# A change to a kernel

A Trainium2 kernel in Tile. Each change is traced through the code before it is run; then its result is given, and at the end why.

## The inputs

From the reference program:

~~~python
D_MODEL = 1024
BATCH = 1
SEQ = 1024
DEPTH = 1
DEC_BATCH = 8
DEC_SEQ = 1
PAST_LEN = 2048
PAGE_SIZE = 128
WINDOWS = (128, 512, 2048)
DILATIONS = (1, 4, 16)
N_GROUPS = 3
H_G = 8
DH_A = 64
A_GROUP = H_G * DH_A
A_QKV = N_GROUPS * A_GROUP
Q_BLOCK = 128
NH_B = 4
DK_B = 256
B_WIDTH = NH_B * DK_B
CONV_B = 4
MLSTM_CHUNK = 64
D_FF = 2816
CONV_F = 3
NUM_BUCKETS = 32
MAX_DISTANCE = 2048
RMS_EPS = 1e-6
IN_SIZES = (A_QKV, A_QKV, A_QKV, B_WIDTH, B_WIDTH, B_WIDTH, B_WIDTH, NH_B, NH_B, D_MODEL, D_MODEL)
IN_COLS = 3 * A_QKV + 4 * B_WIDTH + 2 * NH_B + 2 * D_MODEL
kernel_name = 'dilated_attn_mlstm_gated_hybrid_step'
_drawn_inputs = setup_inputs
def setup_inputs(seed: int = 0) -> dict:
    key = jax.random.key(seed)
    ks = jax.random.split(key, 32)
    f32 = jnp.float32
    def nrm(i, shape, scale):
        return scale * jax.random.normal(ks[i], shape, f32)
    lens = [min(w, PAST_LEN) for w in WINDOWS]
    i_bias = nrm(20, (DEPTH, NH_B), 0.1)
    f_bias = jnp.linspace(3.0, 6.0, NH_B, dtype=f32)[None, :] + nrm(21, (DEPTH, NH_B), 0.1)
    return {
        'x_prompt': nrm(0, (BATCH, SEQ, D_MODEL), 1.0),
        'x_sample': nrm(1, (DEC_BATCH, DEC_SEQ, D_MODEL), 1.0),
        'cache_kv_w128': nrm(2, (DEPTH, DEC_BATCH, lens[0], 2, H_G, DH_A), 1.0),
        'cache_kv_w512': nrm(3, (DEPTH, DEC_BATCH, lens[1], 2, H_G, DH_A), 1.0),
        'cache_kv_w2048': nrm(4, (DEPTH, DEC_BATCH, lens[2], 2, H_G, DH_A), 1.0),
        'state_mlstm_conv': nrm(5, (DEPTH, DEC_BATCH, CONV_B - 1, 2 * B_WIDTH), 1.0),
        'state_mlstm_C': nrm(6, (DEPTH, DEC_BATCH, NH_B, DK_B, DK_B), 0.1),
        'state_mlstm_n': nrm(7, (DEPTH, DEC_BATCH, NH_B, DK_B), 0.1),
        'state_mlstm_m': nrm(8, (DEPTH, DEC_BATCH, NH_B), 1.0),
        'state_ffn_conv': nrm(9, (DEPTH, DEC_BATCH, CONV_F - 1, 2 * D_FF), 1.0),
        'rel_bias': nrm(10, (NUM_BUCKETS, N_GROUPS * H_G), 0.2),
        'norm1_g': 1.0 + nrm(11, (DEPTH, D_MODEL), 0.02),
        'w_in': nrm(12, (DEPTH, D_MODEL, IN_COLS), D_MODEL ** -0.5),
        'mconv_w': nrm(13, (DEPTH, CONV_B, 2 * B_WIDTH), CONV_B ** -0.5),
        'mconv_b': nrm(14, (DEPTH, 2 * B_WIDTH), 0.02),
        'mgate_b': jnp.stack([i_bias, f_bias], axis=1),
        'w_pa': nrm(15, (DEPTH, A_GROUP, D_MODEL), A_GROUP ** -0.5),
        'w_pb': nrm(16, (DEPTH, B_WIDTH, D_MODEL), B_WIDTH ** -0.5),
        'w_o': nrm(17, (DEPTH, D_MODEL, D_MODEL), D_MODEL ** -0.5),
        'norm2_g': 1.0 + nrm(18, (DEPTH, D_MODEL), 0.02),
        'w_up': nrm(19, (DEPTH, D_MODEL, 2 * D_FF), D_MODEL ** -0.5),
        'fconv_w': nrm(22, (DEPTH, CONV_F, 2 * D_FF), CONV_F ** -0.5),
        'fconv_b': nrm(23, (DEPTH, 2 * D_FF), 0.02),
        'w_down': nrm(24, (DEPTH, D_FF, D_MODEL), D_FF ** -0.5),
        'final_norm_g': 1.0 + nrm(25, (D_MODEL,), 0.02),
    }
def setup_inputs(seed=0):
    import zlib
    import numpy as np
    out = dict(_drawn_inputs(seed))
    spreads = {}
    factors = {'rel_bias': 3.809, 'norm2_g': 2.885, 'fconv_b': 3.689, 'final_norm_g': 2.805}
    for name, (base, spread) in spreads.items():
        noise = np.random.default_rng([zlib.crc32(name.encode()), seed]).standard_normal(out[name].shape)
        drawn = base * np.exp(spread * noise) if base else spread * noise
        out[name] = jnp.asarray(drawn.astype(out[name].dtype))
    for name, factor in factors.items():
        out[name] = (out[name] * factor).astype(out[name].dtype)
    return out
~~~

## The kernel

This version passes the check below. Parts that the changes do not touch are left out, as marked.

~~~python
from contextlib import ExitStack
import math
import concourse.bass as bass
import concourse.tile as tile
from concourse import mybir
from concourse._compat import with_exitstack
F32 = mybir.dt.float32
F32R = mybir.dt.float32r
ACTF = mybir.ActivationFunctionType
ALU = mybir.AluOpType
AX = mybir.AxisListType
S = 1024
NB = 8
T = S + NB
DM = 1024
# ... lines 16 to 21 left out
CQB, CKB, CVB, COB, CIF, CGA, CGB = 4608, 5632, 6656, 7680, 8704, 8712, 9736
DFF = 2816
NFF = DFF // 128
# ... lines 25 to 41 left out
):
# ... lines 43 to 48 left out
    dram = ctx.enter_context(tc.tile_pool(name="dram", bufs=1, space=bass.MemoryType.DRAM))
    const = ctx.enter_context(tc.tile_pool(name="const", bufs=1))
# ... lines 51 to 53 left out
    c2 = ap_stack.enter_context(tc.tile_pool(name="c2", bufs=1, reuse_waits="tile"))
    ap_ = ap_stack.enter_context(tc.tile_pool(name="ap", bufs=NA, reuse_waits="tile"))
    class Phase:
# ... lines 57 to 59 left out
        def next(self):
            self.close()
            self.stack = ExitStack()
            self.pool = self.stack.enter_context(tc.tile_pool(name=f"wk{self.n}", bufs=3, reuse_waits="tile"))
            self.n += 1
# ... lines 65 to 68 left out
        def tile(self, *a, **k):
            return self.pool.tile(*a, **k)
    wk = Phase()
    wk.next()
    pp = ctx.enter_context(tc.tile_pool(name="pp", bufs=3, space=bass.MemoryType.PSUM))
    px = ctx.enter_context(tc.tile_pool(name="px", bufs=5, space=bass.MemoryType.PSUM))
    def A(name, cols=T, dt=F32):
        return ap_.tile([128, cols], dt, tag="A", name=name)
# ... lines 77 to 79 left out
    def X(name):
        return px.tile([128, 512], F32, tag="x", name=name)
    def dma_w(out, in_):
        nc.sync.dma_start(out=out, in_=in_)
    def dma_in(out, in_):
        nc.gpsimd.dma_start(out=out, in_=in_)
    def dma_out(out, in_):
        nc.gpsimd.dma_start(out=out, in_=in_)
    in_order = tc.keep_in_program_order
    vec_d = dram.tile([24, 384], F32, name="vec_d")
    rep_d = [dram.tile([n, 128, 384], F32, name=f"rep_d{i}") for i, n in enumerate((2, 6, 8, 8))]
    gate_d = dram.tile([8, S], F32, name="gate_d")
    gates_d = dram.tile([8, NB], F32, name="gates_d")
    mprow_d = dram.tile([32, 2], F32, name="mprow_d")
    mprev_d = dram.tile([4, 8], F32, name="mprev_d")
    mx_d = dram.tile([32, 128], F32, name="mx_d")
    dec_d = dram.tile([32, 1], F32, name="dec_d")
    scs_d = dram.tile([32, 3], F32, name="scs_d")
    ss = const.tile([128, 16], F32, name="ss")
    ident = const.tile([128, 128], F32, name="ident")
    maskT = c2.tile([128, 128], F32, name="maskT")
# ... lines 101 to 103 left out
    def load_x(i):
        xn[i] = A(f"xn{i}")
# ... lines 106 to 111 left out
    gbc = A("gbc")
    dma_w(gbc[:, 0:DM], _bcast(norm1_g, 0, [[0, 128], [1, DM]]))
    dma_w(ident, cst[:, 0:128])
# ... lines 115 to 131 left out
    def split_w(raw, k, m, pin=False):
        if pin and pin == "A":
            hi, lo = A("whi", 1024, F32R), A("wlo", 1024, F32R)
# ... lines 135 to 140 left out
    def split(raw, hi, lo, n, pin=False):
        a = nc.scalar.copy(hi[:, 0:n], raw[:, 0:n])
        b = nc.vector.tensor_tensor(out=lo[:, 0:n], in0=raw[:, 0:n], in1=hi[:, 0:n].bitcast(F32), op=ALU.subtract)
        if pin:
            in_order(a)
            in_order(b)
# ... lines 147 to 159 left out
        ps = X("ppx") if wide and ci else pp.tile([128, 512], F32, tag="pp", name="pp")
# ... lines 161 to 166 left out
    junk = [A("junk0"), A("junk1")]
    hT = acts_kt
    o = in_order
    rst = [wk.tile([128, 4], F32, tag="rst", name="rst", bufs=9) for _ in range(9)]
# ... lines 171 to 186 left out
    def norm1_c(i):
# ... lines 188 to 190 left out
        for k0 in (0, 4):
            ps = X("pxt")
            for k in range(4):
                nc.tensor.transpose(ps[:, k * 128:k * 128 + n], xn[i][0:n, (k0 + k) * 128:(k0 + k + 1) * 128], ident[0:n, 0:n])
            pv = ps.rearrange("p (k t) -> p k t", t=128)[:, :, 0:n]
            hi, lo = act_hi[:, k0:k0 + 4, t0:t0 + n], act_lo[:, k0:k0 + 4, t0:t0 + n]
            o(nc.scalar.copy(hi, pv))
            parts.append((lo, pv, hi))
        return parts
    def norm1_d(parts):
        for lo, pv, hi in parts:
            o(nc.vector.tensor_tensor(out=lo, in0=pv, in1=hi.bitcast(F32), op=ALU.subtract))
# ... lines 203 to 205 left out
    raws.append(raw_w(w_in2[:, AQ:AQ + 128]))
    raws.append(raw_w(w_in2[:, 2 * AQ:2 * AQ + 128]))
# ... lines 208 to 210 left out
    rb = c2.tile([33, 24], F32, name="rb")
    dma_w(rb[0:32, :], rel_bias)
    nc.vector.memset(rb[32:33, :], 1.0)
    ohA = [A("oh"), A("oh")]
# ... lines 215 to 218 left out
    for i in range(9):
# ... lines 220 to 225 left out
        if i in (1, 2, 3):
            first_w.append(split_w(*raws[len(first_w)], pin="A" if i == 3 else True))
    e4 = const.tile([128, 32], F32, name="e4")
    nc.vector.tensor_reduce(out=e4, in_=ident.rearrange("p (c i) -> p i c", c=4), axis=AX.X, op=ALU.add)
# ... lines 230 to 232 left out
    nc.tensor.transpose(pg[:, 0:8], g2row, ident[0:8, 0:8])
    gT = const.tile([128, 8], F32, name="gT")
    nc.vector.tensor_copy(gT, pg[:, 0:8])
    wk.next()
    def wt(shape, name):
        return wk.tile(shape, F32, tag=name, name=name, bufs=1)
    for g in range(3):
        oh = ohA[g // 2][0:33, (g % 2) * 384:(g % 2 + 1) * 384]
        pv = X("pv")
        nc.tensor.matmul(pv[0:8, 0:384], rb[:, g * 8:(g + 1) * 8], oh, start=True, stop=True)
        if g % 2 == 0:
            vecs = A("vec")
        vec = vecs[0:8, (g % 2) * 384:(g % 2 + 1) * 384]
        nc.vector.tensor_copy(vec, pv[0:8, 0:384])
# ... lines 247 to 253 left out
    nc.vector.tensor_copy(rbx, rb.rearrange("k (i h) -> k i h", h=2).unsqueeze(2).to_broadcast([33, 12, 8, 2]))
    pz = wt([128, 3, 256], "pz")
    nc.gpsimd.memset(pz, 0.0)
    qk16 = wt([128, 3, 8, 2], "qk16")
    nc.gpsimd.memset(qk16, 0.0)
    pd = wt([16, 3, 32], "pd")
    nc.gpsimd.memset(pd, 0.0)
    smp = wt([128, 4, 3, 3, 8], "smp")
    stn_d = [dram.tile([S, 12], F32, name=f"stn_d{p}") for p in range(4)]
# ... lines 263 to 268 stand in the diff
    class Unit:
        def __init__(self, pair, g, st):
            self.pair, self.g, self.st = pair, g, st
        def steps(self):
            pair, g = self.pair, self.g
            d = DIL[g]
            self.qkv = [A("qT"), A("kT"), A("vT")]
            evacs = []
            for kind, dst in enumerate(self.qkv):
                def evac(ci, t0, n, ps, kind=kind, dst=dst):
                    npm = min(n, S - t0)
                    if g == 0:
                        dv, sv = dst[:, t0:t0 + npm], ps[:, 0:npm]
                    else:
                        dv = dst[:, 0:S].rearrange("p (r u) -> p r u", r=d)[:, :, t0 // d:(t0 + npm) // d]
                        sv = ps[:, 0:npm].rearrange("p (u r) -> p r u", r=d)
                    if kind == 0:
                        nc.scalar.mul(dv, sv, -0.125)
                    elif kind == 1:
                        nc.scalar.copy(dv, sv)
                    else:
                        nc.vector.tensor_copy(dv, sv)
                    if npm < n:
                        if kind == 0:
                            nc.vector.tensor_scalar(out=smp[:, pair, kind, g, :], in0=ps[:, npm:n], scalar1=-0.125, scalar2=None, op0=ALU.mult)
                        else:
                            nc.vector.tensor_copy(smp[:, pair, kind, g, :], ps[:, npm:n])
                evacs.append(evac)
            if pair == 0 and g == 0:
                for ci in range(len(CHUNKS)):
                    for k in range(3):
                        proj_chunk(first_w[k], hT, evacs[k], ci)
                        yield
            else:
                for kind, evac in enumerate(evacs):
                    col = kind * AQ + g * 512 + pair * 128
                    w = load_w(w_in2[:, col:col + 128])
                    for ci in range(len(CHUNKS)):
                        proj_chunk(w, hT, evac, ci)
                        yield
            attn_tiles(self)
        def slots(self):
            return attn_slots(self)
    def attn_tiles(un):
        pair, g = un.pair, un.g
        qT, kT, vT = un.qkv
        vn = A("vn")
        kn = A("kn")
        keep = ((7,), (1, 3, 5, 7), tuple(range(8)))[g]
        for src, dst, blks in ((vT, vn, tuple(range(8))), (kT, kn, keep)):
            for b0 in range(0, len(blks), 4):
                bl = blks[b0:b0 + 4]
                pt = X("ptr")
                for i, b in enumerate(bl):
                    nc.tensor.transpose(pt[:, i * 128:(i + 1) * 128], src[:, b * 128:(b + 1) * 128], ident)
# ... lines 324 to 331 left out
                else:
                    nc.scalar.copy(dv, sv)
        for kv, src in ((0, kn), (1, vn)):
# ... lines 335 to 337 left out
            elif g == 1:
# ... lines 339 to 344 left out
        for hd in range(2):
            gh = g * 8 + pair * 2 + hd
# ... lines 347 to 354 left out
            bias.append(bt)
        un.vn, un.bias = vn, bias
    def attn_slots(un):
# ... lines 358 to 364 stand in the diff
            prev = (g == 0 and b > 0) or (g == 1 and b % 2 == 1)
            nk = 2 if prev else 1
            return nk, b - (nk - 1)
        G = 4 if g == 2 else 2
        groups = [range(b, b + G) for b in range(0, 8, G)]
        def chained(ms):
            for m in ms:
                in_order(m)
        def stage_s(bs):
            ss_ = [X("s"), X("s")]
            at, c = {}, 0
            for b in bs:
                at[b] = c
                c += span(b)[0] * 128
            def matmuls():
                for b in bs:
                    nk, k0 = span(b)
                    kw = nk * 128
                    for hd in range(2):
                        pr = slice(hd * 64, (hd + 1) * 64)
                        yield nc.tensor.matmul(ss_[hd][:, at[b]:at[b] + kw], qT[pr, b * 128:(b + 1) * 128], kT[pr, k0 * 128:k0 * 128 + kw], start=True, stop=True)
            chained(matmuls())
            for b in bs:
                kw = span(b)[0] * 128
                for hd in range(2):
                    sb = wk.tile([128, 256], F32, tag="sb", name="sb", bufs=8)
                    cm = (g * 8 + b) * 4 + hd
                    cl = (g * 8 + b) * 4 + 2 + hd
                    nc.vector.tensor_tensor_reduce(
                        out=sb[:, 0:kw], in0=ss_[hd][:, at[b]:at[b] + kw], in1=bias[hd][:, 256 - kw:256], scale=1.0, scalar=3e38,
                        op0=ALU.add, op1=ALU.min, accum_out=st[:, cm:cm + 1],
                    )
                    nc.scalar.activation(out=sb[:, 0:kw], in_=sb[:, 0:kw], func=ACTF.Exp, scale=-1.0, bias=st[:, cm:cm + 1], accum_out=st[:, cl:cl + 1])
                    live[(b, hd)] = sb
        def stage_t(bs):
            work = [(b, hd, i) for b in bs for hd in range(2) for i in range(span(b)[0])]
            banks = [work[i:i + 4] for i in range(0, len(work), 4)]
            pts = {}
            def matmuls():
                for bank in reversed(banks):
                    pt = X("pt")
                    for x, (b, hd, i) in reversed(list(enumerate(bank))):
                        yield nc.tensor.transpose(pt[:, x * 128:(x + 1) * 128], live[(b, hd)][:, i * 128:(i + 1) * 128], ident)
# ... lines 408 to 413 left out
            for b in bs:
                for hd in range(2):
                    live.pop((b, hd))
            live[bs] = pts
        def stage_v(bs):
            pts = live.pop(bs)
            def matmuls():
                for b in bs:
# ... lines 422 to 426 left out
                    for i in range(nk):
                        kb = k0 + i
                        for hd in range(2):
                            pr = slice(hd * 64, (hd + 1) * 64)
                            yield nc.tensor.matmul(
                                po[pr, bi * 128:(bi + 1) * 128], vn[:, kb * 128 + hd * 64:kb * 128 + hd * 64 + 64],
                                pts[(b, hd, i)], start=(i == 0), stop=(i == nk - 1),
                            )
            chained(matmuls())
            for b in bs:
# ... lines 437 to 440 left out
                if g == 0:
                    nc.any.tensor_copy(oT[:, half * 512:(half + 1) * 512], po)
                else:
                    hr = d // 2
                    dv = oT[:, 0:S].rearrange("p (u r) -> p r u", r=d)[:, half * hr:(half + 1) * hr, :]
                    nc.any.tensor_copy(dv, po.rearrange("p (r u) -> p r u", r=hr))
        n = len(groups)
        for x in range(n + 2):
            if x < n:
                stage_s(groups[x])
            if 0 <= x - 2 < n:
# ... lines 452 to 457 stand in the diff
            sv = st[:, g * 32:(g + 1) * 32].rearrange("p (b k) -> p b k", k=4)
            if g == 0:
                dma_out(_bcast(stn_d[pair][:, :], 0, [[12, 128], [1536, 8], [1, 4]]), sv)
            elif g == 1:
# ... lines 462 to 464 left out
                for q in range(2):
                    dma_out(_bcast(stn_d[pair][:, :], q * 12 + 8, [[192, 64], [24, 8], [1, 4]]), sv[q * 64:(q + 1) * 64])
    def combine_b(pair):
# ... lines 468 to 473 stand in the diff
        in_order(tt(out=M, in0=nm[0], in1=nm[1], op=ALU.min))
        tt(out=M, in0=M, in1=nm[2], op=ALU.min)
        e = [fw[:, 2 + g] for g in range(3)]
# ... lines 477 to 482 stand in the diff
        tt(out=den, in0=el[0], in1=el[1], op=ALU.add)
        tt(out=den, in0=den, in1=el[2], op=ALU.add)
        nc.vector.reciprocal(den, den)
# ... lines 486 to 533 stand in the diff
        sb = wk.tile([16, 387], F32, tag="ssb", name="ssb", bufs=1)
        nc.scalar.copy(sb, pb[0:16, 0:387])
# ... lines 536 to 565 stand in the diff
        for g in range(3):
            vt = vts[g]
# ... lines 568 to 577 stand in the diff
        for hd in range(2):
# ... lines 579 to 584 stand in the diff
    def gates_proj():
        dma_w(maskT, cst[:, 128:256])
        gsb = A("gsb")
        gb_sb = c2.tile([8, 1], F32, name="gb_sb")
# ... lines 589 to 594 left out
    def gates_log():
        ig = G("ig")
        fx = G("fx")
        for dst, r0 in ((ig, 0), (fx, 4)):
            dma_in(dst[:, 0:128], gate_d[r0:r0 + 4, :].rearrange("h (c t) -> (h c) t", t=128))
            dma_in(dst[:, 128:129], gates_d[r0:r0 + 4, :].rearrange("h (b u) -> (h b) u", u=1))
        lf = G("lf")
# ... lines 602 to 609 stand in the diff
        nc.vector.tensor_tensor(out=gb, in0=ga, in1=ga, op=ALU.mult)
        nc.vector.tensor_scalar(out=gc, in0=gb, scalar1=1.0 / 17.0, scalar2=1.0 / 15.0, op0=ALU.mult, op1=ALU.add)
# ... lines 612 to 617 stand in the diff
        def scan(src, op, name):
            cur = src
            for i, d in enumerate((1, 2, 4, 8, 16, 32, 64)):
                nxt = G(f"{name}{i}")
# ... lines 622 to 650 stand in the diff
        nc.vector.tensor_copy(rows[:, 0:128], aa[:, 0:128])
        nc.scalar.activation(out=rows[:, 128:256], in_=mxx[:, 0:128], func=ACTF.Exp, scale=-1.0, bias=mprev)
        nmxl = c2.tile([32, 1], F32, name="nmxl")
        nc.vector.tensor_scalar(out=nmxl, in0=mxx[:, 127:128], scalar1=-1.0, scalar2=None, op0=ALU.mult)
        nc.scalar.activation(out=rows[:, 256:384], in_=aa[:, 0:128], func=ACTF.Exp, bias=nmxl)
        emt = G("emt")
        nc.vector.tensor_tensor(out=emt[:, 0:128], in0=bcum[:, 0:128], in1=mxx[:, 0:128], op=ALU.add)
        nc.scalar.activation(out=rows[:, 384:512], in_=emt[:, 0:128], func=ACTF.Exp, scale=-1.0)
        decr = c2.tile([32, 1], F32, name="decr")
        nc.scalar.activation(out=decr, in_=mprev, func=ACTF.Exp, bias=nmxl)
        dma_out(dec_d[:, :], decr)
# ... lines 662 to 670 stand in the diff
        nc.vector.tensor_scalar(out=scs[:, 5:6], in0=scs[:, 4:5], scalar1=-1.0, scalar2=None, op0=ALU.mult)
        nc.scalar.activation(out=scs[:, 0:1], in_=scs[:, 3:4], func=ACTF.Exp, bias=scs[:, 5:6])
        nc.scalar.activation(out=scs[:, 1:2], in_=ig[:, 128:129], func=ACTF.Exp, bias=scs[:, 5:6])
        nc.scalar.activation(out=scs[:, 2:3], in_=scs[:, 5:6], func=ACTF.Exp)
        for h in range(4):
# ... lines 676 to 681 stand in the diff
        dma_in(decb, _bcast(dec_d[:, :], 0, [[0, 128], [1, 32]]))
        sc8 = c2.tile([8, 4, 3], F32, name="sc8")
        dma_in(sc8, scs_d[:, :].rearrange("(h b) k -> b h k", b=8))
        scb = c2.tile([128, 96], F32, name="scb")
        dma_in(scb, _bcast(scs_d[:, :], 0, [[0, 128], [1, 96]]))
        scb3 = scb.rearrange("p (h b k) -> p h b k", b=8, k=3)
        pcx = X("pcx")
        for i in range(4):
            nc.tensor.transpose(pcx[:, i * 32:(i + 1) * 32], rows[:, i * 128:(i + 1) * 128], ident[0:32, 0:32])
        gcol = c2.tile([128, 128], F32, name="gcol")
        nc.vector.tensor_copy(gcol, pcx[:, 0:128])
        return gcol, decb, sc8, scb3
    tga_d = dram.tile([DM, T], F32, name="tga_d")
    tgb_d = dram.tile([512, T], F32, name="tgb_d")
# ... lines 696 to 699 left out
    def gate_steps(dst_d, col0, js):
        for j in js:
            tg = A("tga")
            def evac(ci, t0, n, ps, tg=tg):
                nc.scalar.activation(out=tg[:, t0:t0 + n], in_=ps[:, 0:n], func=ACTF.Tanh, scale=0.5)
            w = load_w(w_in2[:, col0 + j * 128:col0 + (j + 1) * 128])
            for ci in range(len(CHUNKS)):
                proj_chunk(w, hT, evac, ci)
                yield
            dma_out(dst_d[j * 128:(j + 1) * 128, :], tg[:, 0:T])
    def gate_a(j):
        tg = A("tga")
        gate(tg, CGA + j * 128)
        dma_out(tga_d[j * 128:(j + 1) * 128, :], tg[:, 0:T])
    def gate_b(j):
        tg = A("tgb0")
        gate(tg, CGB + j * 128)
        dma_out(tgb_d[j * 128:(j + 1) * 128, :], tg[:, 0:T])
    def rows_load(srcs, alloc):
        tiles, c = [], 128
        for src in srcs:
            n, at = src.shape[0], 0
            while at < n:
                if c == 128:
                    tiles.append([alloc(), 0])
                    c = 0
                step = min(n - at, 128 - c)
                dma_w(tiles[-1][0][c:c + step, :], src[at:at + step, :])
                c += step
                at += step
                tiles[-1][1] = c
        return tiles
    def rows_T(tiles, out):
        p0 = 0
        for t, cnt in tiles:
            ps = X("prow")
            in_order(nc.tensor.transpose(ps[:, 0:cnt], t[0:cnt, :], ident[0:cnt, 0:cnt]))
            nc.scalar.copy(out[:, p0:p0 + cnt], ps[:, 0:cnt])
            p0 += cnt
# ... lines 739 to 801 stand in the diff
    for stage in range(12):
# ... lines 803 to 826 stand in the diff
                dma_out(kvs[g][0].rearrange("b o k h c -> b (o k) (h c)")[:, kv, pair * 128:(pair + 1) * 128], sn_d[pair][(kv + 1) * 24 + g * 8:(kv + 1) * 24 + g * 8 + 8, :])
    wk.next()
    ut = c2.tile([128, 11, 16], F32, name="ut")
    qm = c2.tile([128, 2, 256], F32, name="qm")
# ... lines 831 to 833 left out
    def conv_in(j, col, scl):
        u = A("u", UW)
# ... lines 836 to 838 left out
        def evac(ci, t0, n, ps):
            npm = min(n, S - t0)
            nc.scalar.copy(u[:, 3 + t0:3 + t0 + npm], ps[:, 0:npm])
            if npm < n:
                nc.scalar.copy(sv[:, :, 3], ps[:, npm:n])
# ... lines 844 to 846 left out
        z = A("z", ZW)
# ... lines 848 to 850 left out
        th = A("th", ZW)
# ... lines 852 to 854 left out
    class Head:
        def __init__(self, h):
            self.h = h
            self.q, self.k, self.o = [None, None], [None, None], [None, None]
            self.vt = [None, None]
            self.va = {}
            self.C = [None, None]
            self.kw, self.P, self.num = {}, {}, {}
            self.new = wk.tile([128, 4, 2, 8], F32, tag="new", name="new", bufs=2)
            self.steps = [
                lambda: self.qk(1, 0), lambda: self.qk(1, 1), lambda: self.qk(0, 0), lambda: self.qk(0, 1),
                lambda: self.v(0), lambda: self.v(1), lambda: self.ogate(0), lambda: self.ogate(1),
            ]
# ... lines 868 to 873 left out
        def ogate(self, f):
            o = A("tO")
# ... lines 876 to 881 left out
        def v(self, f):
            vt = A("vTm")
            def evac(ci, t0, n, ps):
                nc.scalar.copy(vt[:, t0:t0 + n], ps[:, 0:n])
# ... lines 886 to 889 left out
        def weights(self):
            WT = A("WT")
            dma_in(WT[:, 0:S], _bcast(mx_d[:, :], self.h * 1024, [[0, 128], [1, 1024]]))
            w3 = WT[:, 0:S].rearrange("p (c t) -> p c t", t=128)
            nc.vector.tensor_tensor(out=w3, in0=w3, in1=maskT.unsqueeze(1).to_broadcast([128, 8, 128]), op=ALU.add)
# ... lines 895 to 898 left out
        def stage_a(self, c):
            i = self.h * 8 + c
            cs = slice(c * 128, (c + 1) * 128)
            pk = X("pkm")
            for f in range(2):
                nc.tensor.transpose(pk[:, f * 128:(f + 1) * 128], self.k[f][:, cs], ident)
            for f in range(2):
                nc.tensor.transpose(pk[:, 256 + f * 128:256 + (f + 1) * 128], self.vt[f][:, cs], ident)
# ... lines 907 to 913 left out
            for f in range(2):
                nc.tensor.matmul(s[:, 0:128], self.k[f][:, cs], self.q[f][:, cs], start=(f == 0), stop=(f == 1))
# ... lines 916 to 918 left out
        def stage_b(self, c):
            i = self.h * 8 + c
            cs = slice(c * 128, (c + 1) * 128)
            va, kw, P = self.va.pop(c), self.kw.pop(c), self.P.pop(c)
            num = wk.tile([128, 257], F32, tag="num", name="num", bufs=2)
            if c:
                ni = X("ni")
                for f in range(2):
                    nc.tensor.matmul(ni[:, 0:257], self.q[f][:, cs], self.C[f], start=(f == 0), stop=(f == 1))
# ... lines 928 to 949 left out
        def stage_c(self, c):
            cs = slice(c * 128, (c + 1) * 128)
            hn = self.num.pop(c)
            ph = X("ph")
            bt = wk.tile([128, 2, 128], F32, tag="bt", name="bt", bufs=2)
            for f in range(2):
                nc.tensor.transpose(ph[:, f * 128:(f + 1) * 128], hn[:, f * 128:(f + 1) * 128], ident)
            for f in range(2):
                nc.vector.scalar_tensor_tensor(out=bt[:, f, :], in0=self.o[f][:, cs], scalar=1.0, in1=ph[:, f * 128:(f + 1) * 128], op0=ALU.add, op1=ALU.mult)
            dma_out(bT_d[self.h * 256:(self.h + 1) * 256, cs].rearrange("(f p) t -> p f t", p=128), bt)
# ... lines 960 to 980 left out
        def new_tokens(self, stage):
# ... lines 982 to 985 left out
            if stage == 0:
                self.nat = []
                for w in range(3):
                    ps = X("pnat")
                    t = t8(f"nat{w}")
                    for f in range(2):
                        nc.tensor.transpose(ps[0:8, f * 128:(f + 1) * 128], new[:, w, f, :], ident)
                    nc.vector.tensor_copy(t, ps[0:8, 0:256])
                    self.nat.append(t)
# ... lines 995 to 998 left out
                self.vms = dram.tile([8, 256], F32, name=f"vms{h}")
# ... lines 1000 to 1003 left out
            if stage == 1:
# ... lines 1005 to 1020 left out
            if stage == 1:
                self.c0 += [self.load_state(b) for b in range(4, NB)]
            if stage in (1, 2):
                self.vb = A("vb", 1024)
                dma_in(self.vb, _bcast(self.vms[:, :], (stage - 1) * 1024, [[0, 128], [1, 1024]]))
                for b in range(4 * (stage - 1), 4 * stage):
                    c0 = self.c0[b]
                    for f in range(2):
                        c = 2 * (b % 2) + f
                        m = nc.tensor.matmul(self.pn[32 * c:32 * c + 32, 0:256], qm[:, f, b * 32:(b + 1) * 32], c0[:, f * 256:(f + 1) * 256], start=(b < 2), stop=(b >= NB - 2))
                        if b % 2 or f:
                            in_order(m)
# ... lines 1033 to 1036 left out
            if stage == 3:
                c8, v8 = self.c8, self.nat[2]
                nc.vector.tensor_scalar(out=v8, in0=v8, scalar1=c8[:, 2:3], scalar2=None, op0=ALU.mult)
                ns = wk.tile([128, 256], F32, tag="kw", name="ns", bufs=2)
                nc.scalar.copy(ns, self.pn[:, 0:256])
# ... lines 1042 to 1060 left out
        after = Head(h + 1) if h < 3 else None
# ... lines 1062 to 1066 left out
        ps = X("put")
# ... lines 1068 to 1086 left out
    xp = ctx.enter_context(tc.tile_pool(name="xp", bufs=8, reuse_waits="tile"))
    wk.next()
    def M16(name, dt=F32):
        return wk.tile([128, T], dt, tag="M16", name=name, bufs=16)
    def R(name):
        return wk.tile([128, T], F32, tag="R", name=name, bufs=2)
# ... lines 1093 to 1104 left out
    for j in range(KT):
        mg.append(xp.tile([128, T], F32, tag="x1", name="mg"))
# ... lines 1107 to 1115 left out
        def evac_a(ci, t0, n, ps, tg=mg[j]):
# ... lines 1117 to 1120 left out
        def evac_b(ci, t0, n, ps, tg=tgb[j], m=mg[j]):
# ... lines 1122 to 1135 left out
    ps = X("pxs")
# ... lines 1137 to 1155 left out
        def evac_o(ci, t0, n, ps, j=j, xt=xt, xj=xj, finish=finish):
# ... lines 1157 to 1190 left out
        ps = X("prb")
# ... lines 1192 to 1198 left out
        return wk.tile([128, cols], dt, tag="A3", name=name, bufs=NF)
# ... lines 1200 to 1276 left out
        ps = pp.tile([128, 512], F32, tag="pp", name="ppd") if banks[0] % 2 else X("ppd")
# ... lines 1278 to 1299 left out
    steps = [(j, half) for j in range(NFF) for half in range(2)]
# ... lines 1301 to 1351 left out
def kernel(**inputs):
# ... lines 1353 to 1359 left out
    for name in _INS:
        a = _np.ascontiguousarray(inputs[name])
        arrays[f"in_{name}_dram"] = a
        args.append(nc.dram_tensor(f"in_{name}_dram", a.shape, _mybir.dt.from_np(a.dtype), kind="ExternalInput").ap())
    for name, a in zip(("cst", "oneh"), _constants()):
        arrays[f"in_{name}_dram"] = a
        args.append(nc.dram_tensor(f"in_{name}_dram", a.shape, F32, kind="ExternalInput").ap())
    for i, shape in enumerate(_OUTS):
        args.append(nc.dram_tensor(f"out_{i}_dram", shape, F32, kind="ExternalOutput").ap())
# ... lines 1369 to 1372 left out
~~~

## The check

Each version is built for the chip and then run in the instruction-level simulator with its race detector on. The run must end, and the outputs must be finite and agree with the reference within bounds. A version can fail by a data race, a semaphore race, a deadlock, NaN or inf, wrong values, a read of memory that it has not written, or a refusal by the build. The simulator fills memory that was never written with NaN and refuses most reads of bytes that still belong to an earlier tile. Tile gives a tile its slot at its first write; tiles of one tag take their slots in the order in which the code first writes them, while other ready work may be reordered; a deadlock over slots is found when the kernel is built. The race detector takes semaphore waits and drains, with what follows from them, as order. Queue order serves between TensorE's matmuls and transposes, except in the row-tile case below; on another engine it does not order a compute instruction's write after an earlier compute instruction's read, whatever the distance. It also counts as data races, when nothing orders them, two engines on one PSUM bank and 32-partition quadrant, reads included; two matmuls from different row tiles of one tiling mode into one bank and quadrant; and two Pool instructions in which different Q7 cores both read or both write the same 16 partitions, the cores being counted from each operand's start partition. A wait on an engine's compute instruction covers its earlier compute instructions. Most reads of SBUF or PSUM bytes last written under another tensor's name are refused, padding included.

## Change 1, to the kernel above

~~~diff
--- before.py
+++ after.py
@@ -263,6 +263,7 @@
     f_d = [dram.tile([48, 128], F32, name=f"f_d{p}") for p in range(4)]
     sn_d = [dram.tile([72, 128], F32, name=f"sn_d{p}") for p in range(4)]
     aT_d = dram.tile([512, T], F32, name="aT_d")
+    o_d = [[dram.tile([128, S], F32, name=f"o_d{p}_{g}") for g in range(3)] for p in range(4)]
     bT_d = dram.tile([DM, T], F32, name="bT_d")
     def perm(ap, g):
         return ap.rearrange("p (r u) -> p u r", r=DIL[g]) if g else ap
@@ -358,7 +359,7 @@
         pair, g, st = un.pair, un.g, un.st
         d = DIL[g]
         (qT, kT, _), vn, bias = un.qkv, un.vn, un.bias
-        oT = un.oT = A("oT")
+        oT = A("oT")
         live = {}
         pos = [None, None]
         def span(b):
@@ -452,6 +453,8 @@
                 stage_v(groups[x - 2])
             if 0 <= x - 1 < n:
                 stage_t(groups[x - 1])
+            if x == n + 1:
+                dma_out(o_d[pair][g][:, :], oT[:, 0:S])
             yield
     def combine_a(pair, st):
         for g in range(3):
@@ -468,6 +471,7 @@
         tt = nc.vector.tensor_tensor
         sg = wk.tile([128, 8, 3, 2, 2], F32, tag="sg", name="sg", bufs=2)
         dma_in(sg.rearrange("p b g k h -> p b (g k h)"), _bcast(stn_d[pair][:, :], 0, [[12, 128], [1536, 8], [1, 12]]))
+        yield
         fw = wk.tile([128, 8, 8, 2], F32, tag="fw", name="fw", bufs=2)
         M, den = fw[:, 0], fw[:, 1]
         nm = [sg[:, :, g, 0, :] for g in range(3)]
@@ -477,6 +481,7 @@
         for g in range(3):
             tt(out=e[g], in0=M, in1=nm[g], op=ALU.subtract)
         nc.scalar.activation(out=fw[:, 2:5], in_=fw[:, 2:5], func=ACTF.Exp)
+        yield
         el = [fw[:, 5 + g] for g in range(3)]
         for g in range(3):
             tt(out=el[g], in0=e[g], in1=sg[:, :, g, 1, :], op=ALU.mult)
@@ -486,48 +491,76 @@
         ff = wk.tile([128, 3, 2, 8], F32, tag="ff", name="ff", bufs=2)
         for g in range(3):
             tt(out=ff[:, g].rearrange("p h b -> p b h"), in0=e[g], in1=den, op=ALU.mult)
+        yield
         ps = X("pst")
         nc.tensor.transpose(ps[0:48, 0:128], ff.rearrange("p g h b -> p (g h b)"), ident)
         fr = wk.tile([48, 128], F32, tag="fr", name="fr", bufs=2)
-        nc.vector.tensor_copy(fr, ps[0:48, 0:128])
+        nc.scalar.copy(fr, ps[0:48, 0:128])
         dma_out(f_d[pair][:, :], fr)
-    def combine_c(pair, oT):
+        yield
+    def combine_c(pair):
         tt = nc.vector.tensor_tensor
-        for g in range(3):
-            t = A("fbc")
+        acc = None
+        loaded = {}
+        def load(g):
+            t, v = A("fbc"), A("ob")
             dma_in(t[:, 0:S], _bcast(f_d[pair][:, :], g * 2048, [[1024, 2], [0, 64], [1, 1024]]))
-            in_order(tt(out=oT[g][:, 0:S], in0=oT[g][:, 0:S], in1=t[:, 0:S], op=ALU.mult))
-        tt(out=oT[0][:, 0:S], in0=oT[0][:, 0:S], in1=oT[1][:, 0:S], op=ALU.add)
-        tt(out=oT[0][:, 0:S], in0=oT[0][:, 0:S], in1=oT[2][:, 0:S], op=ALU.add)
-        dma_out(aT_d[pair * 128:(pair + 1) * 128, 0:S], oT[0][:, 0:S])
+            dma_in(v[:, 0:S], o_d[pair][g][:, :])
+            loaded[g] = t, v
+        load(0)
+        yield
+        load(1)
+        yield
+        for g in range(3):
+            t, v = loaded.pop(g)
+            in_order(tt(out=v[:, 0:S], in0=v[:, 0:S], in1=t[:, 0:S], op=ALU.mult))
+            if g == 0:
+                acc = v
+                load(2)
+            else:
+                tt(out=acc[:, 0:S], in0=acc[:, 0:S], in1=v[:, 0:S], op=ALU.add)
+            if g == 2:
+                dma_out(aT_d[pair * 128:(pair + 1) * 128, 0:S], acc[:, 0:S])
+            yield
     def sample_a(pair):
         ps = X("psn")
         nc.tensor.transpose(ps[0:72, 0:128], smp[:, pair].rearrange("p k g b -> p (k g b)"), ident)
         sn = wk.tile([72, 128], F32, tag="sn", name="sn", bufs=2)
         nc.vector.tensor_copy(sn, ps[0:72, 0:128])
         dma_out(sn_d[pair][:, :], sn)
-    def sample_b(pair):
+    def sample_steps(pair):
         tt = nc.vector.tensor_tensor
         sc = wk.tile([128, 3, 16], F32, tag="sc", name="sc", bufs=2)
-        for g in range(3):
+        kq = {}
+        def load(g):
             kt = A("kt", 1024)
             W = min(WIN[g], 2048)
             dma_w(kt.rearrange("p (b c) -> p b c", b=8), _bcast(caches[g], pair * 128, [[DIL[g] * 1024, 128], [W * 1024, 8], [1, 128]]))
             qb = A("qb", 1024)
             dma_in(qb, _bcast(sn_d[pair][:, :], g * 1024, [[0, 128], [1, 1024]]))
+            kq[g] = kt, qb
+        load(0)
+        yield
+        load(1)
+        yield
+        for hd in range(2):
+            pr = slice(hd * 64, (hd + 1) * 64)
+            tt(out=qk16[pr, :, :, hd], in0=smp[pr, pair, 0], in1=smp[pr, pair, 1], op=ALU.mult)
+        vd = wk.tile([128, 3, 8, 2], F32, tag="vd", name="vd", bufs=1)
+        nc.vector.tensor_copy(vd, smp[:, pair, 2].unsqueeze(3).to_broadcast([128, 3, 8, 2]))
+        yield
+        for g in range(3):
+            kt, qb = kq.pop(g)
             in_order(tt(out=qb, in0=qb, in1=kt, op=ALU.mult))
             nc.vector.tensor_reduce(out=sc[:, g, :], in_=qb.rearrange("p (i c) -> p i c", c=64), axis=AX.X, op=ALU.add)
-        return sc
-    def sample_c(pair, sc):
-        tt = nc.vector.tensor_tensor
+            if g == 0:
+                load(2)
+            yield
         vts = []
         for g in range(3):
             vts.append(A("vt", 1024))
             W = min(WIN[g], 2048)
             dma_w(vts[g].rearrange("p (b c) -> p b c", b=8), _bcast(caches[g], 512 + pair * 128, [[DIL[g] * 1024, 128], [W * 1024, 8], [1, 128]]))
-        for hd in range(2):
-            pr = slice(hd * 64, (hd + 1) * 64)
-            tt(out=qk16[pr, :, :, hd], in0=smp[pr, pair, 0], in1=smp[pr, pair, 1], op=ALU.mult)
         pb = X("psb")
         for g in range(3):
             nc.tensor.matmul(pb[0:16, g * 129:(g + 1) * 129], rbx[:, g * 4 + pair].rearrange("k b h -> k (b h)"), ohs[:, g, :], start=True, stop=True)
@@ -536,30 +569,31 @@
         psc = X("psc")
         for g in range(3):
             nc.tensor.transpose(psc[0:16, g * 129:g * 129 + 128], sc[:, g, :], ident)
+        for g in range(3):
             nc.tensor.matmul(psc[0:16, g * 129 + 128:g * 129 + 129], qk16[:, g].rearrange("p b h -> p (b h)"), ones[:, 0:1], start=True, stop=True)
+        yield
         s4 = wk.tile([16, 4], F32, tag="s4", name="s4", bufs=2)
         nc.vector.tensor_tensor_reduce(out=sb, in0=psc[0:16, 0:387], in1=sb, scale=1.0, scalar=3e38, op0=ALU.add, op1=ALU.min, accum_out=s4[:, 0:1])
         nc.scalar.activation(out=sb, in_=sb, func=ACTF.Exp, scale=-1.0, bias=s4[:, 0:1], accum_out=s4[:, 1:2])
+        yield
         nc.vector.reciprocal(s4[:, 2:3], s4[:, 1:2])
         nc.vector.tensor_scalar(out=sb, in0=sb, scalar1=s4[:, 2:3], scalar2=None, op0=ALU.mult)
-        return sb, vts
-    def sample_d(pair, sb, vts):
         sb3 = sb.rearrange("p (g j) -> p g j", g=3)
+        for g in range(3):
+            nc.vector.tensor_scalar(out=pd[:, g, 0:16], in0=ident[0:16, 0:16], scalar1=sb3[:, g, 128:129], scalar2=None, op0=ALU.mult)
+        yield
         ppt = X("ppt")
         for g in range(3):
             nc.tensor.transpose(ppt[:, g * 16:(g + 1) * 16], sb3[:, g, 0:128], ident[0:16, 0:16])
+        pv = X("pv16")
+        for g in range(3):
+            nc.tensor.transpose(pv[0:16, g * 128:(g + 1) * 128], vd[:, g].rearrange("p b h -> p (b h)"), ident)
         for g in range(3):
             pzv = _bcast(pz[:, g, :], 0, [list(pz.ap[0]), [34, 8], [1, 2]])
             nc.vector.tensor_copy(pzv, ppt[:, g * 16:(g + 1) * 16].rearrange("p (b h) -> p b h", h=2))
-        vd = wk.tile([128, 3, 8, 2], F32, tag="vd", name="vd", bufs=1)
-        nc.vector.tensor_copy(vd, smp[:, pair, 2].unsqueeze(3).to_broadcast([128, 3, 8, 2]))
-        pv = X("pv16")
-        for g in range(3):
-            nc.tensor.transpose(pv[0:16, g * 128:(g + 1) * 128], vd[:, g].rearrange("p b h -> p (b h)"), ident)
         v16 = wk.tile([16, 384], F32, tag="v16", name="v16", bufs=1)
         nc.scalar.copy(v16, pv[0:16, 0:384])
-        for g in range(3):
-            nc.vector.tensor_scalar(out=pd[:, g, 0:16], in0=ident[0:16, 0:16], scalar1=sb3[:, g, 128:129], scalar2=None, op0=ALU.mult)
+        yield
         po = X("pos")
         for g in range(3):
             nc.tensor.matmul(po[0:32, 0:128], pd[:, g, :], v16[:, g * 128:(g + 1) * 128], start=(g == 0), stop=False)
@@ -568,10 +602,10 @@
             for b in range(NB):
                 c = b % 4
                 m = nc.tensor.matmul(po[32 * c:32 * c + 32, 0:128], pz[:, g, b * 32:(b + 1) * 32], vt[:, b * 128:(b + 1) * 128], start=(g == 0 and b == c and c > 0), stop=(g == 2 and b >= 4))
-                if b:
-                    in_order(m)
+                in_order(m)
         so = wk.tile([128, 128], F32, tag="dg", name="so", bufs=2)
         nc.vector.tensor_copy(so, po[:, 0:128])
+        yield
         pt = X("pso")
         nc.tensor.matmul(pt[:, 0:16], so, e4[:, 0:16], start=True, stop=True)
         asT = wk.tile([128, 8], F32, tag="asT", name="asT", bufs=1)
@@ -579,6 +613,7 @@
             pr = slice(hd * 64, (hd + 1) * 64)
             nc.vector.tensor_copy(asT[pr, :], pt[pr, 0:16].rearrange("p (b h) -> p h b", h=2)[:, hd, :])
         dma_out(aT_d[pair * 128:(pair + 1) * 128, S:T], asT)
+        yield
     gt = {}
     def G(name, n=129):
         return wk.tile([32, n], F32, tag="gate", name=name, bufs=8)
@@ -602,8 +637,10 @@
         ga = G("ga")
         gb = G("gbt")
         gc = G("gct")
+        yield
         in_order(nc.vector.scalar_tensor_tensor(out=ga, in0=fx, scalar=-1.0, in1=fx, op0=ALU.mult, op1=ALU.min))
         nc.scalar.activation(out=ga, in_=ga, func=ACTF.Exp)
+        yield
         nc.vector.tensor_scalar(out=gb, in0=ga, scalar1=2.0, scalar2=None, op0=ALU.add)
         nc.vector.reciprocal(gb, gb)
         nc.vector.tensor_tensor(out=ga, in0=ga, in1=gb, op=ALU.mult)
@@ -612,6 +649,8 @@
         for d in (13, 11, 9, 7, 5, 3, 1):
             nc.vector.tensor_tensor(out=gc, in0=gc, in1=gb, op=ALU.mult)
             nc.vector.tensor_scalar(out=gc, in0=gc, scalar1=1.0 / d, scalar2=None, op0=ALU.add)
+            if d % 3 == 1:
+                yield
         nc.vector.tensor_tensor(out=gc, in0=gc, in1=ga, op=ALU.mult)
         nc.vector.tensor_scalar(out=lf, in0=fx, scalar1=0.0, scalar2=None, op0=ALU.min)
         nc.vector.scalar_tensor_tensor(out=lf, in0=gc, scalar=-2.0, in1=lf, op0=ALU.mult, op1=ALU.add)
@@ -622,29 +661,38 @@
                 nc.vector.tensor_copy(nxt[:, 0:d], cur[:, 0:d])
                 nc.vector.tensor_tensor(out=nxt[:, d:128], in0=cur[:, d:128], in1=cur[:, 0:128 - d], op=op)
                 cur = nxt
+                if d in (2, 16, 64):
+                    yield
             return cur
-        bcum = scan(lf, ALU.add, "cs")
+        bcum = yield from scan(lf, ALU.add, "cs")
         aa = G("aa")
         nc.vector.tensor_tensor(out=aa[:, 0:128], in0=ig[:, 0:128], in1=bcum[:, 0:128], op=ALU.subtract)
-        amax = scan(aa, ALU.max, "cm")
+        amax = yield from scan(aa, ALU.max, "cm")
         gt.update(ig=ig, lf=lf, bcum=bcum, aa=aa, amax=amax)
         lastc = c2.tile([32, 2], F32, name="lastc")
         nc.vector.tensor_copy(lastc[:, 0:1], bcum[:, 127:128])
         nc.vector.tensor_copy(lastc[:, 1:2], amax[:, 127:128])
         dma_out(mprow_d[:, :], lastc)
+        yield
     def gates_max():
         l4 = c2.tile([4, 16], F32, name="l4")
         dma_in(l4, mprow_d[:, :].rearrange("(h c) k -> h (c k)", c=8))
         mp4 = c2.tile([4, 9], F32, name="mp4")
         nc.vector.memset(mp4[:, 0:1], 0.0)
+        yield
         for c in range(8):
             in_order(nc.vector.scalar_tensor_tensor(out=mp4[:, c + 1:c + 2], in0=l4[:, 2 * c + 1:2 * c + 2], scalar=mp4[:, c:c + 1], in1=l4[:, 2 * c:2 * c + 1], op0=ALU.max, op1=ALU.add))
         dma_out(mprev_d[:, :], mp4[:, 0:8])
         dma_out(mmp.rearrange("o b h -> h (o b)"), mp4[:, 8:9])
+        yield
     def gates_rows():
         ig, lf, bcum, aa, amax = (gt[k] for k in ("ig", "lf", "bcum", "aa", "amax"))
         mprev = c2.tile([32, 1], F32, name="mprev")
         dma_in(mprev, mprev_d[:, :].rearrange("h (c u) -> (h c) u", u=1))
+        m0 = c2.tile([32, 1], F32, name="m0")
+        for h in range(4):
+            dma_in(m0[h * 8:(h + 1) * 8, :], st_m[0][:, h:h + 1])
+        yield
         mxx = G("mxx")
         in_order(nc.vector.tensor_scalar(out=mxx[:, 0:128], in0=amax[:, 0:128], scalar1=mprev, scalar2=None, op0=ALU.max))
         rows = A("rows")[0:32, 0:512]
@@ -662,9 +710,7 @@
         negmx = G("negmx")
         nc.vector.tensor_scalar(out=negmx[:, 0:128], in0=mxx[:, 0:128], scalar1=-1.0, scalar2=None, op0=ALU.mult)
         dma_out(mx_d[:, :], negmx[:, 0:128])
-        m0 = c2.tile([32, 1], F32, name="m0")
-        for h in range(4):
-            dma_in(m0[h * 8:(h + 1) * 8, :], st_m[0][:, h:h + 1])
+        yield
         scs = c2.tile([32, 8], F32, name="scs")
         nc.vector.tensor_tensor(out=scs[:, 3:4], in0=lf[:, 128:129], in1=m0, op=ALU.add)
         nc.vector.tensor_tensor(out=scs[:, 4:5], in0=scs[:, 3:4], in1=ig[:, 128:129], op=ALU.max)
@@ -676,6 +722,7 @@
             dma_out(mms[0][:, h:h + 1], scs[h * 8:(h + 1) * 8, 4:5])
         dma_out(scs_d[:, :], scs[:, 0:3])
         gt["rows"] = rows
+        yield
     def gates_cols():
         rows = gt["rows"]
         decb = c2.tile([128, 32], F32, name="decb")
@@ -739,63 +786,72 @@
         return out
     def row_tile():
         return wk.tile([128, 128], F32, tag="rowsT", name="rowsT", bufs=4)
-    def weave(slots, steps, n):
-        slots = list_of(slots)
+    def weave(unit, steps, n, plan):
+        slots, ns, at = (unit.slots(), 4 if unit.g == 2 else 6, 0) if unit else (iter(()), 0, 0)
         for i in range(n):
-            while slots.todo and slots.at * n <= i * slots.n:
-                slots.run()
+            if at * n <= i * ns and at < ns:
+                next(slots, None)
+                at += 1
+            for gen in plan.get(i, ()):
+                next(gen, None)
             next(steps, None)
-        while slots.todo:
-            slots.run()
-        for _ in steps:
-            pass
-    class list_of:
-        def __init__(self, unit):
-            self.n = 4 if unit.g == 2 else 6
-            self.at = 0
-            self.gen = unit.slots()
-        @property
-        def todo(self):
-            return self.at < self.n
-        def run(self):
-            next(self.gen, None)
-            self.at += 1
-    def extras(stage):
+        for gen in (slots, steps):
+            for _ in gen:
+                pass
+    def tables_steps():
+        mcv_r = rows_load([mconv_w[0].rearrange("i (j p) -> (i j) p", p=128), mconv_b.rearrange("o (j p) -> (o j) p", p=128)], row_tile)
+        mst_r = rows_load([st_conv[0].rearrange("b i (j p) -> (b i j) p", p=128)], row_tile)
+        yield
+        mcv = got["mcv"] = rows_T(mcv_r, c2.tile([128, 80], F32, name="mcv"))
+        m3 = mcv.rearrange("p (i j) -> p i j", j=16)
+        nc.vector.tensor_scalar(out=m3[:, :, 0:8], in0=m3[:, :, 0:8], scalar1=0.5, scalar2=None, op0=ALU.mult)
+        nc.vector.tensor_scalar(out=m3[:, :, 8:16], in0=m3[:, :, 8:16], scalar1=1.0 / 32.0, scalar2=None, op0=ALU.mult)
+        yield
+        got["mst"] = rows_T(mst_r, c2.tile([128, 384], F32, name="mst"))
+        yield
+    def plan_of(stage):
         pair, g = divmod(stage, 3)
+        plan = {}
+        def at(gen, *steps):
+            for i in steps:
+                plan.setdefault(i, []).append(gen)
         if pair:
             if g == 0:
-                combine_b(pair - 1)
-                got["sc"] = sample_b(pair - 1)
+                got["cb"], got["sa"], got["cc"] = combine_b(pair - 1), sample_steps(pair - 1), combine_c(pair - 1)
+                at(got["cb"], 0, 4, 5, 7)
+                at(got["sa"], 1, 2, 3, 6, 8)
             elif g == 1:
-                combine_c(pair - 1, got["oT"][pair - 1])
-                got["sb"] = sample_c(pair - 1, got["sc"])
+                at(got["sa"], 0, 2, 3, 5, 6, 8)
+                at(got["cc"], 3, 5, 8)
             else:
-                sample_d(pair - 1, *got["sb"])
+                at(got["sa"], 1)
+                at(got["cc"], 2, 5)
         if stage == 1:
-            gates_log()
+            got["gl"] = gates_log()
+            at(got["gl"], *range(9))
         elif stage == 2:
-            gates_max()
+            at(got["gl"], *range(9))
+            got["gm"] = gates_max()
+            at(got["gm"], 8)
         elif stage == 3:
-            gates_rows()
-        elif stage == 5:
-            got["gates"] = gates_cols()
+            at(got["gm"], 1)
+            got["gr"] = gates_rows()
+            at(got["gr"], 3)
+        elif stage == 4:
+            at(got["gr"], 4, 7)
         elif stage == 7:
-            got["mcv_r"] = rows_load([mconv_w[0].rearrange("i (j p) -> (i j) p", p=128), mconv_b.rearrange("o (j p) -> (o j) p", p=128)], row_tile)
-            got["mst_r"] = rows_load([st_conv[0].rearrange("b i (j p) -> (b i j) p", p=128)], row_tile)
+            got["tb"] = tables_steps()
+            at(got["tb"], 0)
         elif stage == 8:
-            mcv = got["mcv"] = rows_T(got["mcv_r"], c2.tile([128, 80], F32, name="mcv"))
-            m3 = mcv.rearrange("p (i j) -> p i j", j=16)
-            nc.vector.tensor_scalar(out=m3[:, :, 0:8], in0=m3[:, :, 0:8], scalar1=0.5, scalar2=None, op0=ALU.mult)
-            nc.vector.tensor_scalar(out=m3[:, :, 8:16], in0=m3[:, :, 8:16], scalar1=1.0 / 32.0, scalar2=None, op0=ALU.mult)
-            got["mst"] = rows_T(got["mst_r"], c2.tile([128, 384], F32, name="mst"))
-    got = {"oT": {}}
-    sts = [wk.tile([128, 96], F32, tag="st", name="st", bufs=2) for _ in range(2)]
-    units = []
-    for stage in range(12):
+            at(got["tb"], 2, 7)
+        return plan
+    got = {}
+    units = [None] * 12
+    def unit(stage):
         pair, g = divmod(stage, 3)
-        if g == 0:
-            st = sts[pair] if pair < 2 else wk.tile([128, 96], F32, tag="st", name="st", bufs=2)
-        units.append(Unit(pair, g, st))
+        st = units[stage - 1].st if g else wk.tile([128, 96], F32, tag="st", name="st", bufs=2)
+        units[stage] = Unit(pair, g, st)
+    unit(0)
     for _ in units[0].steps():
         pass
     gates_proj()
@@ -803,24 +859,25 @@
         pair, g = divmod(stage, 3)
         un = units[stage]
         if stage < 11:
-            weave(un, units[stage + 1].steps(), 9)
+            unit(stage + 1)
+            weave(un, units[stage + 1].steps(), 9, plan_of(stage))
         else:
-            weave(un, gate_steps(tga_d, CGA, range(2)), 6)
+            weave(un, gate_steps(tga_d, CGA, range(2)), 6, plan_of(stage))
         if g == 2:
-            got["oT"][pair] = [units[pair * 3 + i].oT for i in range(3)]
             combine_a(pair, un.st)
             sample_a(pair)
-        extras(stage)
+        if stage == 5:
+            got["gates"] = gates_cols()
     gcol, decb, sc8, scb3 = got["gates"]
     mcv3 = got["mcv"].rearrange("p (i j) -> p i j", j=16)
     mst4 = got["mst"].rearrange("p (b i j) -> p j b i", b=8, i=3)
-    combine_b(3)
-    sc = sample_b(3)
-    gate_a(2)
-    sb = sample_c(3, sc)
-    gate_a(3)
-    sample_d(3, *sb)
-    combine_c(3, got["oT"][3])
+    cb, sa, cc = combine_b(3), sample_steps(3), combine_c(3)
+    weave(None, gate_steps(tga_d, CGA, (2, 3)), 6, {
+        0: (sa, cb, sa, sa), 1: (cb, sa), 2: (cb, sa), 3: (cb, sa, sa), 4: (sa, cc), 5: (sa, sa, cc),
+    })
+    for gen in (sa, cc):
+        for _ in gen:
+            pass
     for g in range(3):
         for kv in range(2):
             for pair in range(4):
~~~

### Trace

1. Hunks in order.
 - `o_d`: twelve new DRAM tiles [128, 1024].
 - `attn_slots`: `oT` becomes local. It is stored to `o_d[pair][g]` at `x == n + 1`.
 - `combine_b`: becomes a generator. The `fr` evacuation moves from VectorE to ScalarE.
 - `combine_c`: a generator that reloads `o_d` into tag-"A" tiles `ob`.
 - `sample_b/c/d`: merged into `sample_steps`. `qk16`, `vd` and `pd` are written earlier, the `psc` transposes are grouped, and `in_order(m)` now covers b = 0.
 - `gates_log/max/rows`: generators. The load of `m0` moves up.
 - `weave`, `tables_steps`, `plan_of`, `unit` replace `extras`, `list_of`, `sts`.
 - Stage loop and tail are rewritten with explicit plans.

2. Does each generator reach its end in time? `sample_steps` yields after load(0), load(1), qk16/vd, g=0, g=1, g=2, psc, Exp, pd, v16, so, asT, which is 12. The plan gives five at `1, 2, 3, 6, 8`, six at `0, 2, 3, 5, 6, 8` and one at `1`, so 12. `combine_b` yields 4 and gets `0, 4, 5, 7`. `combine_c` yields 5 (two loads, three products) and gets `3, 5, 8` and `2, 5`. All match.

3. Gate generators. `gates_log` yields once after `gc`, once after Exp, then at `d % 3 == 1` for 13, 7 and 1, three in each scan, and one at the end: 2+3+3+3+1 = 12. It gets nine trips in stage 1 and nine in stage 2, so it ends at stage 2, i = 2. `next(gen, None)` makes the surplus harmless. `gates_max` starts at stage 2, i = 8 and ends at stage 3, i = 1. `gates_rows` starts at stage 3, i = 3 and takes its third step at stage 4, i = 7, where `gt["rows"]` is set. `gates_cols` runs after stage 5. `yield from scan(...)` hands back `cur`, so `bcum` and `amax` are tiles and not generators.

4. Does `weave` run every slot? With ns = 6, n = 9 the test `at * n <= i * ns` fires at i = 0, 2, 3, 5, 6, 8: six slots. With ns = 4 it fires at 0, 3, 5, 7. Stage 11 (n = 6, ns = 4) fires at 0, 2, 3, 5. The final loop drains slots and then steps, so `attn_tiles` still comes after the last slot, and `un.vn`, `un.bias` exist when the next weave begins.

5. Is `oT` complete when stored? For g = 0, n = 4: x = 5 runs `stage_v(groups[3])`, skips `stage_t` since x-1 = 4, then issues `dma_out(o_d[pair][g][:, :], oT[:, 0:S])`. For g = 2, n = 2, x = 3 does `stage_v(groups[1])`. Both halves are evacuated by the printed `nc.any.tensor_copy` lines before the store in program order. The exact lines that pick `half` are left out but untouched.

6. Who writes the DRAM bytes before the reload? `o_d[pair][0..2]` are stored within stages 3p..3p+2, and `combine_c(pair)` loads from stage 3p+4, i = 3. `f_d[pair]` is stored in stage 3p+3 at i = 7. Both queues are GpSimd, and the Trainium skill (DMA: Bandwidth & Descriptors) warns that two DMAs on one queue are not ordered and that only the full completion semaphore orders a dependent read. `o_d` is a pool tile under the same name on both sides, so the framework sees the write-then-read and emits that wait, just as it must for `f_d`. The loads cover 0:S of `t` and `v`, and the products, the adds and the store to `aT_d` read only 0:S. No unwritten byte is read.

7. PSUM of `psc`: three transposes first, then three `start=True` matmuls in columns 128, 257, 386. By the Trainium skill (PSUM), a first matmul clears the written bits of the whole bank in its quadrant, not the data. Each transpose column is already final and each matmul is a one-instruction group, so nothing later accumulates over cleared bits. Grouping them is safe.

8. PSUM of `po`: the `pd` group opens quadrant 0 with `start=(g == 0)`. For c = 0, `start=(g == 0 and b == c and c > 0)` is False, so b = 0 adds to it. For c = 1, 2, 3 the first write is b = c with start True, in its own quadrant, and b = 4..7 accumulate. Added `in_order(m)` at b = 0 only pins the existing order; its operands `pz` and `vt` are produced earlier in the program, so the pin makes no cycle.

9. Shared tiles across pairs: `qk16`, `pd`, `pz` and bufs=1 `ssb`, `vd`, `v16`, `asT`. Pair p's last readers are at step 12 in stage 3p+5, i = 1; pair p+1 begins in stage 3p+6. One sample generator is alive at a time, so these reuses follow program order with tracked dependencies. `vd` is now held from step 3 to step 10, which still ends before the next pair.

10. Could tag "A" run out of slots? NA is in a left-out line. Printed live count, new, at stage 4, i = 6..8: `oT` 1, `vn` 1, next q/k/v 3, `vts` 3, two fbc/ob pairs 4, `rows` 1, total 13. At i = 8 the sample step precedes `load(2)`, since `at(got["sa"], ...)` is listed first, so `vts` are dead by then. Old code at stage 5's `attn_tiles`: three `oT`, three `vts`, q/k/v/vn/kn 5, `rows` 1, total 12. Whether `bt` draws on this tag is not printed. The startup holds nine `xn`, `gbc`, two junk, two `oh` and whi/wlo, up to 16 names, though these need not overlap. A thirteenth slot therefore cannot be decided here. A small overshoot would also be survivable where each held tile's readers precede the waiting write in program order; otherwise the later write waits for them.

11. Does such a wait close a cycle? At i = 6 the newest write, `vT`, would wait for, say, `vts`, whose reader `po` needs `pz`, `pd` and `v16`. Those derive from `kt`, `qb` and `smp` of the earlier pair, none of which needs `vT`; but `po` follows `vT` in program order and `in_order` pins its `pz` matmuls behind the `pd` ones. The attention slots use the current unit's tiles, not `vT`. This remains the main residual risk.

12. PSUM tag "x" (5 slots): `psc` lives across a yield, and `po` of attention lives across slots. With two score banks or two transpose banks that makes 4; `ppt` with `pv16` and `po` makes 3. Within five.

13. Tail: `sa` gets 3, 1, 1, 2, 1, 2 = 10, then the drain runs two more. `cb` ends at i = 3 and `cc` loads from i = 4, after `f_d`. `mcv` and `mst` are set in stage 8 at i = 2 and 7. `rowsT` holds 1 + 3 = 4 tiles for bufs=4. `m0` is written by four DMAs covering 32 rows before `scs` reads it.

14. Legality: ScalarE may read PSUM for `fr`; no GpSimd or DMA touches PSUM. `qk16` takes both inputs from the same start partition. No new SBUF tag appears.

15. Weighing: every count, producer and group start closes. The riskiest new access is the `ob` reload of `o_d`, closed by the tracked pool tile written under the same name at `x == n + 1`. The unseen slot count leaves a modest chance of deadlock. The forecast is a pass.

Verdict before the run: it passes the check (chance of passing: 81 in 100).

### Result

The version passed the check.

## Why change 1 passed

A near version produced NaN or inf:

~~~text
NonfiniteError: aT_d_409 has 131072 nan elements, 99.2248062015504%
~~~

From that version to this one:

~~~diff
--- before.py
+++ after.py
@@ -826,5 +826,5 @@
             else:
                 at(got["sa"], 1)
-                at(got["cc"], 3, 6)
+                at(got["cc"], 2, 5)
         if stage == 1:
             got["gl"] = gates_log()
~~~

The easiest break is a generator whose last step falls at an index its stage never reaches. `weave` consults `plan.get(i, ())` only for `i in range(n)`. Stages 0 to 10 pass n = 9, but stage 11 passes `weave(un, gate_steps(tga_d, CGA, range(2)), 6, plan_of(stage))`, so its indices stop at 5. Its closing loop drains only `slots` and `steps`, not plan generators.

`combine_c` needs five `next` calls: `load(0)`, `load(1)` and three products, the fifth issuing `dma_out(aT_d[...], acc[:, 0:S])`. Three come from `at(got["cc"], 3, 5, 8)`, two from `at(got["cc"], 2, 5)`. Index 5 exists in stage 11, so pair 2 is stored. The tail then makes a new `combine_c(3)` and drains it, but never resumes pair 2's.

The near version had `at(got["cc"], 3, 6)`. In stages 5 and 8 index 6 is reached; in stage 11 it is not, so pair 2's last product and store were never issued. The message fits: 131072 = 128 x 1024, and 99.22% makes the block 132096 = 128 x 1032, one pair's rows of `aT_d`. Columns S:T were finite because `sample_steps` stores them separately. The message does not name the pair; the code gives pair 2. The deciding rule is the code's loop bound, with the simulator's NaN fill exposing it.

On a chip. No chip run of this version is shown, and a pass in the simulator leaves that open.

The trace in hindsight. The forecast was right. Step 2 counted the resumes correctly (12, 4 and 5), and step 4 noted that stage 11 has n = 6. The two were never joined: no step compared plan indices with that bound, and the index 5 that just fits went unnoticed. The deciding line was therefore counted but not tested at its edge. Step 15 put the greatest risk in the `ob` reload instead.

Steps 10, 11 and 12 rested on left-out lines: NA, the tile behind `bt`, and where attention's `po` comes from. The pass settles that the build found no slot deadlock. It also settles for the simulator the `o_d` and `f_d` reload order of step 6.

To carry over. When work is split into generators resumed at planned loop indices, compare each index with the trip count of every stage that uses the plan, the short last stage above all, and check whether leftover generators are drained before their names are reassigned.
